# A change to a kernel

A Trainium2 kernel in Tile for eight cores. Each change is traced through the code before it is run; then its result is given, and at the end why.

## The inputs

From the reference program:

~~~python
D_MODEL = 2048
BATCH = 1
SEQ = 256
DEPTH = 2
HEAD_DIM = 128
ROPE_THETA = 10000.0
Q_BLK = 128
NSA_HEADS = 8
NSA_KV_HEADS = 2
NSA_GROUP = NSA_HEADS // NSA_KV_HEADS
CMP_LEN = 32
CMP_STRIDE = 16
SEL_LEN = 64
SEL_TOPK = 16
WIN = 512
SEL_FORCE = 1.0e4
SB_HEADS = 8
DIFF_HEADS = 8
LAMBDA_STD = 0.1
N_EVEN = (DEPTH + 1) // 2
N_ODD = DEPTH // 2
DEEPNORM_ALPHA = (2.0 * DEPTH) ** 0.25
DEEPNORM_BETA = (8.0 * DEPTH) ** -0.25
LN_EPS = 1e-5
RMS_EPS = 1e-5
A_Q = NSA_HEADS * HEAD_DIM
A_KV = NSA_KV_HEADS * HEAD_DIM
A_GATES = 3 * NSA_HEADS
B_W = SB_HEADS * HEAD_DIM
EVEN_SIZES = (A_Q, A_KV, A_KV, A_KV, A_KV, A_KV, A_KV, A_GATES, A_Q, B_W, B_W, B_W, B_W)
EVEN_IN = A_Q + 6 * A_KV + A_GATES + A_Q + 4 * B_W
EVEN_OUT = A_Q + B_W
C_W = DIFF_HEADS * 2 * HEAD_DIM
ODD_SIZES = (C_W, C_W, C_W, C_W)
ODD_IN = 4 * C_W
ODD_OUT = C_W
kernel_name = 'hybrid_nsa_stickbreak_diffattn_deepnorm'
_drawn_inputs = setup_float32
def setup_float32(seed: int = 0) -> dict:
    key = jax.random.key(0)
    k = jax.random.split(key, 24)
    nrm = lambda kk, shape, sc: jax.random.normal(kk, shape, jnp.float32) * sc
    d = HEAD_DIM
    return {
        'x': nrm(k[0], (BATCH, SEQ, D_MODEL), 1.0),
        'ev_w_in': nrm(k[1], (N_EVEN, D_MODEL, EVEN_IN), D_MODEL ** -0.5),
        'ev_pe_k': nrm(k[2], (N_EVEN, CMP_LEN, d), 0.1),
        'ev_pe_v': nrm(k[3], (N_EVEN, CMP_LEN, d), 0.1),
        'ev_w1_k': nrm(k[4], (N_EVEN, CMP_LEN * d, d), (CMP_LEN * d) ** -0.5),
        'ev_w2_k': nrm(k[5], (N_EVEN, d, d), d ** -0.5),
        'ev_w1_v': nrm(k[6], (N_EVEN, CMP_LEN * d, d), (CMP_LEN * d) ** -0.5),
        'ev_w2_v': nrm(k[7], (N_EVEN, d, d), d ** -0.5),
        'ev_w_out': nrm(k[8], (N_EVEN, EVEN_OUT, D_MODEL), EVEN_OUT ** -0.5 * DEEPNORM_BETA),
        'ev_ln_g': 1.0 + nrm(k[9], (N_EVEN, D_MODEL), 0.02),
        'ev_ln_b': nrm(k[10], (N_EVEN, D_MODEL), 0.02),
        'od_w_in': nrm(k[11], (N_ODD, D_MODEL, ODD_IN), D_MODEL ** -0.5),
        'od_lq1': nrm(k[12], (N_ODD, d), LAMBDA_STD),
        'od_lk1': nrm(k[13], (N_ODD, d), LAMBDA_STD),
        'od_lq2': nrm(k[14], (N_ODD, d), LAMBDA_STD),
        'od_lk2': nrm(k[15], (N_ODD, d), LAMBDA_STD),
        'od_gn_g': 1.0 + nrm(k[16], (N_ODD, DIFF_HEADS * 2 * d), 0.02),
        'od_w_out': nrm(k[17], (N_ODD, ODD_OUT, D_MODEL), ODD_OUT ** -0.5 * DEEPNORM_BETA),
        'od_ln_g': 1.0 + nrm(k[18], (N_ODD, D_MODEL), 0.02),
        'od_ln_b': nrm(k[19], (N_ODD, D_MODEL), 0.02),
    }
def setup_float32(seed=0):
    import zlib
    import numpy as np
    out = dict(_drawn_inputs(seed))
    spreads = {}
    factors = {'ev_pe_k': 8.0,
     'ev_pe_v': 8.0,
     'ev_w1_k': 7.295,
     'ev_w2_k': 7.713,
     'ev_ln_g': 2.714,
     'od_lq1': 3.571,
     'od_lk1': 3.935,
     'od_lq2': 5.347,
     'od_lk2': 5.36,
     'od_gn_g': 8.0,
     'od_ln_g': 2.843,
     'od_ln_b': 2.913}
    for name, (base, spread) in spreads.items():
        noise = np.random.default_rng([zlib.crc32(name.encode()), seed]).standard_normal(out[name].shape)
        drawn = base * np.exp(spread * noise) if base else spread * noise
        out[name] = __import__('jax').numpy.asarray(drawn.astype(out[name].dtype))
    for name, factor in factors.items():
        out[name] = (out[name] * factor).astype(out[name].dtype)
    return out
def setup_inputs():
    return {k: jnp.asarray(v).astype(jnp.bfloat16) for k, v in setup_float32(0).items()}
~~~

## The kernel

This version passes the check below. Parts that the changes do not touch are left out, as marked.

~~~python
import math
import numpy as np
import ml_dtypes
from concourse import mybir, bass
import concourse.tile as tile
from concourse.libnrt import PhysicalAddress, get_dma_mask_from_physical, logical_to_physical_core_id
BF = mybir.dt.bfloat16
F32 = mybir.dt.float32
AF = mybir.ActivationFunctionType
ALU = mybir.AluOpType
AX = mybir.AxisListType
GROUPS = [list(range(8))]
# ... lines 13 to 16 left out
SCALE = 128 ** -0.5
LAM_INIT = 0.8 - 0.6 * math.exp(-0.3)
# ... lines 19 to 32 left out
def _tables():
# ... lines 34 to 36 left out
    tab = np.stack([np.concatenate([np.cos(ang)] * 2, 0), np.concatenate([np.sin(ang)] * 2, 0)], 1)
    return tab.reshape(128, 512).astype(ml_dtypes.bfloat16)
def kernel(tc, ins, outs):
# ... lines 40 to 51 left out
    with tc.sbuf_pool(name="sb", bufs=1) as sb, tc.psum_pool(name="psum", bufs=8) as psp, \
            tc.sbuf_pool(name="wk", bufs=2) as wk, tc.manual_schedule(engines={PE, DVE, ACT, POOL}):
        def ps(shape=(128, 512), dt=F32):
            return psp.tile(list(shape), dt, name="ps", tag="ps")
# ... lines 56 to 59 left out
        nc.scalar.preload_act_table_set("natural_log_exp_and_others")
        consts = {}
        def C(name):
            return consts[name][:]
        def fill(name, cols, value):
            consts[name] = sb.tile([128, cols], BF, name="c_" + name)
# ... lines 66 to 72 left out
        ident = fill("ident", 128, 0.0)
        select(ident[:], ident[:], [[1, 128]], ALU.not_equal, 1.0, 0, -1)
        cs = sb.tile([128, 2, 256], BF, name="cs")
        consts["cos"], consts["sin"] = cs[:, 0, :], cs[:, 1, :]
        evw = ins["ev_w_in"][0].rearrange("(k p) c -> p k c", p=128)
        for h in range(2):
            nc.sync.dma_start(out=xn[:, 0, 1024 * h:1024 * h + 1024], in_=xin[:, 0, 1024 * h:1024 * h + 1024])
        w_kv = sb.tile([128, 16, 256], BF, name="w_kv", tag="wkv")
        for h in range(4):
            nc.sync.dma_start(out=w_kv[:, 4 * h:4 * h + 4], in_=evw[:, 4 * h:4 * h + 4, bass.ds(pid * 195 + 1024, 256)])
        w_T = sb.tile([128, 2, 16, 256], BF, name="w_T", tag="w_T")
        w_N = sb.tile([128, 16, 256], BF, name="w_N", tag="w_N")
        pair, odd = pid // 2, pid % 2
        def block(base):
            return pair * 256 + odd * (base[1] - base[0]) + base[0]
        def load_T(s, base, h):
            return nc.sync.dma_start(out=w_T[:, s, 8 * h:8 * h + 8], in_=evw[:, 8 * h:8 * h + 8, bass.ds(block(base), 256)])
# ... lines 90 to 104 left out
        lq = sb.tile([128, 4, 128], BF, name="lq")
        g2b = sb.tile([128, 2, 256], BF, name="g2b")
        wo1 = sb.tile([128, 16, 256], BF, name="wo1", tag="wkv")
        w_o = sb.tile([128, 4, 16, 256], BF, name="w_o")
        wo2 = sb.tile([128, 16, 256], BF, name="wo2", tag="xnw")
        odw = ins["od_w_in"][0].rearrange("(k p) c -> p k c", p=128)
        def loads(gate, *which):
            for d in which:
                after(d(), gate)
        def ld(out, in_):
            return lambda: nc.sync.dma_start(out=out, in_=in_)
        ld_w1 = [ld(w1[:, v], ins["ev_w1_" + nm][0].rearrange("(l p) e -> p l e", p=128)) for v, nm in enumerate("kv")]
        ld_w2 = [ld(w2[:, v], ins["ev_w2_" + nm][0]) for v, nm in enumerate("kv")]
# ... lines 118 to 124 stand in the diff
        ld_g2 = [ld(g2b[:, a, :], ins[nm][0].partition_broadcast(128)) for a, nm in enumerate(("od_ln_g", "od_ln_b"))]
        kv_mine = sb.tile([128, 2, 195], BF, name="kv_mine")
        kv_all = sb.tile([128, 2, 8, 195], BF, name="kv_all")
# ... lines 128 to 134 left out
        gz_all = sb.tile([128, 8, 2, 258], BF, name="gz_all")
# ... lines 136 to 145 left out
        RX = [sb.tile([128, 2, 256], BF, name="rx%d" % i) for i in range(3)]
        EX = [sb.tile([128, 2, 256], BF, name="ex%d" % i) for i in range(3)]
        with tc.collective(replica_groups=GROUPS, sems=20,
                           shared_outs=[b[:] for b in (kv_all, h_all, ob_all, oa_all, gz_all, st_all, o1_all0, o1_all1, bs_all, f_all, *EX)][:]) as cc:
# ... lines 150 to 153 left out
            for name, op, sign in (("mT", ALU.is_ge, 1), ("mN", ALU.is_ge, -1), ("mSB", ALU.is_gt, 1)):
# ... lines 155 to 164 left out
            nc.gpsimd.tensor_copy(identf[:], ident[:])
            pad = fill("pad", 384, 0.0)
# ... lines 167 to 173 stand in the diff
            def gather(dst, src, pat):
                sem = sems.pop(0)
                inc = cc.remote_dma_broadcast_einops(dst[:], src[:], remote_sem=sem, repeat=pat)
                cc.wait_inc(sem, inc, acquire=[dst[:]])
            def swap(i):
                sem = sems.pop(0)
                for arm in tc.SwitchCoreId([mybir.EngineType.Pool], n=512):
                    r = arm.logical % 8
                    phys = [logical_to_physical_core_id(arm.logical - r + q, arm.node_id_4, trn_type="TRN2") for q in (r, r ^ 1)]
                    tr = []
                    for q, p, lanes in ((r, phys[0], 0x00ff), (r ^ 1, phys[1], 0xff00)):
                        to = PhysicalAddress.from_phys(p)
                        tr.append(bass.RemoteDMATransfer(
                            dma_engine_mask=get_dma_mask_from_physical(phys[0], p) & lanes, srcs=[RX[i][:, q % 2, :]],
                            dsts=[bass.Dst(EX[i][:, r % 2, :], rid=to.rid, pnc=to.pnc, write_sem=sem.sem)],
                            alu_op=bass.HOSTGEN_ALU_COPY))
                    cc.remote_dma_fused(tr)
                cc.wait_inc(sem, 16, acquire=[EX[i][:]], expected_ns=1500)
            def to_rank0(t):
                parts = PARTS[t]
                half = [sems.pop(0) for _ in parts]
                for arm in tc.SwitchCoreId([mybir.EngineType.Pool], n=512):
# ... lines 196 to 201 left out
                        dma_engine_mask=masks[r], srcs=[f_mine[:, t, :]],
                        dsts=[bass.Dst(f_all[:, t, r, :], rid=to.rid, pnc=to.pnc, write_sem=sem.sem)], alu_op=bass.HOSTGEN_ALU_COPY)])
                    if r == 0:
                        for sem, (a, b) in zip(half, parts):
                            cc.wait_inc(sem, sum(bin(m).count("1") for m in masks[a:b]), acquire=[f_all[:, t, a:b]], expected_ns=1500)
            def rows(s, lo=0, hi=16, p=[None]):
                if lo == 0:
                    p[0] = ps((128, 256))
# ... lines 210 to 218 stand in the diff
                    nc.tensor.matmul(p[:, 0:128], C("ones"), C("ones"), start=True, stop=True)
            warm(20)
            xT = sb.tile([128, 16, 256], BF, name="xT", tag="xT")
            for k8 in range(2):
                for t in range(2):
                    p = ps((128, 8, 128), BF)
                    for kk in range(8):
                        k = k8 * 8 + kk
                        nc.tensor.transpose(p[:, kk, :], xn[:, t, k * 128:(k + 1) * 128], C("ident"))
                    if t == 0:
                        nc.vector.tensor_copy(xT[:, k8 * 8:(k8 + 1) * 8, t * 128:(t + 1) * 128], p[:])
                    else:
                        nc.scalar.copy(xT[:, k8 * 8:(k8 + 1) * 8, t * 128:(t + 1) * 128], p[:])
            p = [ps((128, 195)) for _ in range(2)]
# ... lines 233 to 237 left out
            done = nc.scalar.copy(kv_mine[:, 1], p[1][:])
            gather(kv_all, kv_mine, "R p t f -> S p t R f")
            with tc.manual_schedule(engines={PE, DVE, ACT, POOL}):
                kvh = nc.vector.snap(pid // 4)
                def halfT(s, p, h, js=(0, 1)):
# ... lines 243 to 250 stand in the diff
                        nc.tensor.matmul(p[:, lo:hi], a, b, start=(i == 0), stop=False)
                    nc.tensor.matmul(p[:].rearrange("p (b f) -> p b f", f=128)[:, 0:3:2, :], C("ident"),
                                     C(mask).rearrange("p (b f) -> p b f", f=128), start=False, stop=last)
                def scores(p, qT, kT):
                    masked(p, [((0, 128), qT[:, 0:128], kT[:, 0:128]), ((128, 384), qT[:, 128:256], kT[:, 0:256])], "mN")
                def neg_max(p):
                    nm = wk.tile([128, 2], F32, name="nm", bufs=8)
                    nc.vector.tensor_reduce(nm[:, 0:1], p[:, 0:128], AX.X, ALU.max, negate=True)
                    nc.vector.tensor_reduce(nm[:, 1:2], p[:, 128:384], AX.X, ALU.max, negate=True)
                    nc.vector.tensor_scalar(nm[:], nm[:], SCALE, None, ALU.mult)
                    return nm
                def probs(p, nm, sums):
                    pn = wk.tile([128, 384], F32, name="pn", bufs=2)
                    for t, (lo, hi) in enumerate(((0, 128), (128, 384))):
                        nc.scalar.activation(pn[:, lo:hi], p[:, lo:hi], AF.Exp, bias=nm[:, t:t + 1], scale=SCALE, accum_out=sums[t])
                    return pn
                def weighted(pn, w):
                    pw = wk.tile([128, 384], BF, name="pw", bufs=2)
                    for t, (lo, hi) in enumerate(((0, 128), (128, 384))):
                        nc.vector.tensor_scalar(pw[:, lo:hi], pn[:, lo:hi], w[t], None, ALU.mult)
                    return pw
                def transposed(pn):
                    p = ps((128, 384), BF)
                    for b in range(3):
                        nc.tensor.transpose(p[:, 128 * b:128 * b + 128], pn[:, 128 * b:128 * b + 128], C("ident"))
                    return p
                p0 = [ps((128, 256)) for _ in range(2)]
                for h in range(2):
                    halfT(0, p0, h)
                nc.vector.tensor_copy(RX[0][:, 0, :], p0[0][:])
                done = nc.scalar.copy(RX[0][:, 1, :], p0[1][:])
                swap(0)
                loads(done, lambda: load_N(0))
                qaT, kbT, qbT, gbt = EX[0][:, 0, :], EX[0][:, 1, :], EX[1][:, 0, :], EX[1][:, 1, :]
                p1 = [ps((128, 256)) for _ in range(2)]
# ... lines 286 to 290 left out
                for t in range(2):
                    done = nc.vector.tensor_copy(kso[:, t], kv6[:, t, 2:6:2, bass.ds(kvh * 128, 128)])
                loads(done, *ld_w1, *ld_w2)
# ... lines 294 to 297 left out
                nc.scalar.activation(gw[:], gw[:], AF.Exp, scale=-1.0)
                nc.scalar.activation(gw[:], gw[:], AF.Ln, bias=1.0)
                nc.scalar.activation(gg[:], gw[:], AF.Exp, scale=-1.0)
                halfT(1, p1, 1, (0,))
                nc.vector.tensor_copy(RX[1][:, 0, :], p1[0][:])
                pkk = ps((128, 2, 256), BF)
                for b in range(2):
                    for t in range(2):
                        nc.tensor.transpose(pkk[:, b, t * 128:(t + 1) * 128], kso[:, t, b, :], C("ident"))
                pk = [ps((128, 2, 256), BF) for _ in range(2)]
                for v in (1, 0):
                    for b in range(2):
                        for t in range(2):
                            nc.tensor.transpose(pk[v][:, b, t * 128:(t + 1) * 128], kvf[:, t, (2 * v + b) * 128:(2 * v + b + 1) * 128], C("ident"))
                psm = ps((128, 128), BF)
                nc.tensor.transpose(psm[:], small[:], C("ident"))
                kraw = sb.tile([128, 2, 256], BF, name="kraw")
                nc.scalar.copy(kraw[:], pkk[:])
                kvT = [sb.tile([128, 2, 272], BF, name="kvT%d" % v) for v in range(2)]
                nc.vector.tensor_copy(kvT[1][:, :, 0:256], pk[1][:])
                nc.scalar.copy(kvT[0][:, :, 0:256], pk[0][:])
                smT = sb.tile([128, 48], F32, name="smT")
                nc.vector.tensor_copy(smT[:, 0:42], psm[:, 0:42])
                X = sb.tile([128, 4, 15, 4], BF, name="X")
                for v in (1, 0):
                    nc.vector.tensor_tensor(
                        X[:, 2 * v:2 * v + 2],
                        kvT[v][:, :, bass.ds(pid * 4, 240)].rearrange("p b (n l) -> p b n l", l=16)[:, :, :, 0:4],
# ... lines 326 to 344 stand in the diff
                pN = [ps((128, 256)) for _ in range(2)]
                ph, psS, pz, psW = ps((128, 60)), ps((128, 384)), ps((128, 384)), ps((128, 384))
                nc.vector.tensor_tensor(u2[:, 0], pkr[:, 0], C("sin"), ALU.mult)
# ... lines 348 to 380 stand in the diff
                    nc.vector.reciprocal(den[:, b, :], den[:, b, :])
                    nc.vector.scalar_tensor_tensor(den[:, b, :], den[:, b, :], 0.5, gg[:, :, b], ALU.mult, ALU.mult)
                    return [den[:, b, t:t + 1] for t in range(2)]
                hs = sb.tile([128, 2, 15], F32, name="hs")
                hsig = sb.tile([128, 2, 15], F32, name="hsig")
                hT = sb.tile([128, 2, 15], BF, name="hT")
                for v in range(2):
                    nc.vector.tensor_reduce(hs[:, v, :], h_all[:, :, bass.ds(kvh * 15 + 30 * v, 15)].rearrange("p r n -> p n r"), AX.X, ALU.add)
# ... lines 389 to 404 stand in the diff
                kcT = sb.tile([128, 15], BF, name="kcT")
# ... lines 406 to 417 stand in the diff
                for t in range(2):
                    nc.tensor.matmul(pcs[:, t, 0:15], qaT[:, t * 128:(t + 1) * 128], kcT[:], start=True, stop=False)
                    nc.tensor.matmul(pcs[:, t, 0:15], C("ident"), C("mCN")[:, 15 * t:15 * t + 15], start=False, stop=True)
                nmc = sb.tile([128, 2], F32, name="nmc")
                nc.vector.tensor_reduce(nmc[:], pcs[:, :, 0:15], AX.X, ALU.max, negate=True)
                nc.vector.tensor_scalar(nmc[:], nmc[:], 1.0e29, SCALE, ALU.min, ALU.mult)
                pnc = sb.tile([128, 2, 15], F32, name="pnc")
                pwc = sb.tile([128, 2, 15], BF, name="pwc")
                for t in range(2):
                    nc.scalar.activation(pnc[:, t, :], pcs[:, t, 0:15], AF.Exp, bias=nmc[:, t:t + 1], scale=SCALE, accum_out=den[:, 0, t:t + 1])
# ... lines 428 to 431 left out
                nc.scalar.activation(sgbT[:], gbt, AF.Tanh, scale=0.5)
                nc.gpsimd.tensor_scalar(sgbT[:], sgbT[:], 1.0, 0.5, ALU.add, ALU.mult)
                nc.gpsimd.tensor_tensor(sgbT[:], sgbT[:], gbt, ALU.mult)
                pa = ps((128, 384))
                for i, (src, last) in enumerate(((sph, False), (spl, True))):
                    nc.tensor.matmul(pa[:, 0:256], C("tri"), src[:, 0:256], start=(i == 0), stop=False)
                    nc.tensor.matmul(pa[:, 256:384], C("tri"), src[:, 256:384], start=False, stop=False)
                    nc.tensor.matmul(pa[:, 128:256], C("negones"), src[:, 256:384], start=False, stop=last)
                nc.scalar.copy(vcn[:], pc[0:15, 128:256])
                nc.scalar.copy(ptW[:], ptW_[:])
# ... lines 442 to 446 left out
                nc.vector.tensor_tensor(asum[:], pa[:], zm[:], ALU.add)
                pct = ps((128, 256), BF)
                for t in range(2):
                    nc.tensor.transpose(pct[0:15, t * 128:(t + 1) * 128], pwc[:, t, :], C("ident"))
                pgT = ps((128, 256), BF)
                for t in range(2):
                    nc.tensor.transpose(pgT[:, t * 128:(t + 1) * 128], gat[:, t, :], C("ident"))
                pcT = sb.tile([15, 256], BF, name="pcT")
                nc.scalar.copy(pcT[:], pct[0:15, :])
                ta = wk.tile([128, 256], F32, name="sig", tag="sig", bufs=3)
                sga = sb.tile([128, 256], F32, name="sga")
# ... lines 458 to 463 stand in the diff
                    nc.tensor.matmul(poA[:, 128:256], vso[:, 1, b, :], pt[:, 256:384], start=False, stop=False)
                nc.tensor.matmul(poA[:], vcn[:], pcT[:], start=False, stop=True)
                nc.vector.tensor_tensor(oa_T[:], poA[:], sga[:], ALU.mult)
                gather(oa_all, oa_T, "R p f -> S p R f")
                nc.tensor.matmul(po[:, 0:128], vb[:, 0, :], aT[:, 0:128], start=True, stop=True)
                nc.tensor.matmul(po[:, 128:256], vb[:, 0, :], aT[:, 128:256], start=True, stop=False)
# ... lines 470 to 480 stand in the diff
                    for t in range(2):
# ... lines 482 to 489 stand in the diff
                for c in range(2):
                    nc.gpsimd.tensor_copy(gz_all[:, :, :, 256 + c], smT[:, 16 * c:16 * c + 16].rearrange("p (r j) -> p r j", j=2))
                    nc.gpsimd.tensor_copy(gown[:, c, :], smT[:, bass.ds(pid * 2 + 16 * c, 2)])
                nc.gpsimd.tensor_scalar(gal[:], gown[:], ALPHA, None, ALU.mult)
                nc.gpsimd.tensor_scalar(gnT[:], smT[:, 32:34], 0.5 * (1.0 - LAM_INIT), None, ALU.mult)
                for j in range(2):
                    nc.scalar.activation(xog[:, j, :], xoT[:, j, :], AF.Copy, scale=gown[:, 0, j:j + 1])
                nc.scalar.preload_act_table_set("natural_log_exp_and_others")
            z32 = sb.tile([128, 2, 256], F32, name="z32")
            zsq = sb.tile([128, 2, 2, 256], BF, name="zsq")
            pj = [ps((128, 256)) for _ in range(2)]
            for j in range(2):
                for k in range(8):
                    nc.tensor.matmul(pj[j][:], wo1[:, k, j * 128:(j + 1) * 128], oa_all[:, k, :], start=(k == 0), stop=False)
            for j in range(2):
                p = pj[j]
                for k in range(8):
                    nc.tensor.matmul(p[:], wo1[:, 8 + k, j * 128:(j + 1) * 128], ob_all[:, k, :], start=False, stop=(k == 7))
                nc.vector.scalar_tensor_tensor(gz[:, j, :], p[:], gown[:, 0, j:j + 1], xog[:, j, :], ALU.mult, ALU.add)
                nc.vector.tensor_tensor(z32[:, j, :], p[:], xoT[:, j, :], ALU.add)
                gather(gz_all[:, :, j, 0:256], gz[:, j, :], "R p f -> S p R f")
# ... lines 511 to 534 stand in the diff
            x1l = late[:, 1536:2048].rearrange("p (j f) -> p j f", j=2)
# ... lines 536 to 547 stand in the diff
                        nc.vector.tensor_copy(gb[:], p[:, 256:258])
                    B = wk.tile([128, hi - lo], F32, name="B", tag="tmp", bufs=8)
                    nc.vector.tensor_tensor(B[:], p[:, lo:hi], rstd[:, lo:hi], ALU.mult)
                    nc.vector.scalar_tensor_tensor(B[:], nmr[:, lo:hi], gb[:, 0:1], B[:], ALU.mult, ALU.add)
                    return B, gb
                def rope_in(p):
# ... lines 554 to 579 stand in the diff
                    nc.tensor.matmul(pS[:].rearrange("p m f -> p (m f)"), C("ones")[0:8, :], part[:], start=(i == 0), stop=(i == 1))
                stats = sb.tile([128, 8, 256], F32, name="stats", tag="w_N")
                nmu, lnv, rstd, nmr, cosr, sinr, gt0, gt1 = [stats[:, i, :] for i in range(8)]
                nc.scalar.activation(nmr[:], pS[:, 0, :], AF.Square, scale=1.0 / 2048)
                nc.vector.scalar_tensor_tensor(lnv[:], pS[:, 1, :], 1.0 / 2048, nmr[:], ALU.mult, ALU.subtract)
                nc.vector.tensor_scalar(lnv[:], lnv[:], 0.0, EPS, ALU.max, ALU.add)
                nc.scalar.activation(lnv[:], lnv[:], AF.Ln)
                nc.vector.tensor_scalar(nmu[:], pS[:, 0, :], -1.0 / 2048, None, ALU.mult)
# ... lines 588 to 619 stand in the diff
                    psc[a] = ps((128, 384))
                    scores(psc[a], qk[:, a], qk[:, 2 + a])
                def soft(a):
                    nm = wk.tile([128, 2], F32, name="nm", bufs=8)
                    pn = wk.tile([128, 384], F32, name="pn", bufs=2)
                    part = (0, 128), (128, 384)
                    for t, (lo, hi) in enumerate(part):
                        nc.vector.tensor_reduce(nm[:, t:t + 1], psc[a][:, lo:hi], AX.X, ALU.max, negate=True)
# ... lines 628 to 644 stand in the diff
                    v = wk.tile([128, 256], BF, name="vT", tag="raw", bufs=4)
                    nc.scalar.activation(v[:], B[:], AF.Identity, bias=gb[:, 1:2])
                    vT.append(v)
                pn1 = soft(1)
                value(*norm(p4))
                p5 = ps((128, 258))
                mm(p5, 5, 0)
                mm(p5, 5, 1)
                p6, p7 = ps((128, 258)), ps((128, 258))
                mm(p6, 6, 0)
                for j in range(2):
                    nc.gpsimd.tensor_tensor(z32[:, j, :], z32[:, j, :], rstd[:], ALU.mult)
                    nc.gpsimd.tensor_tensor(z32[:, j, :], z32[:, j, :], nmr[:], ALU.add)
                    nc.gpsimd.tensor_scalar(z32[:, j, :], z32[:, j, :], gal[:, 0, j:j + 1], gal[:, 1, j:j + 1], ALU.mult, ALU.add)
                    nc.gpsimd.tensor_copy(x1h[:, j, :], z32[:, j, :])
                    nc.gpsimd.tensor_tensor(x1l[:, j, :], z32[:, j, :], x1h[:, j, :], ALU.subtract)
# ... lines 661 to 663 left out
                nc.vector.scalar_tensor_tensor(dn[:, 1, :], dn[:, 1, :], lam[:, 2:3], dn[:, 0, :], ALU.mult, ALU.mult)
                pd = wk.tile([128, 384], BF, name="pw", bufs=2)
                for t, (lo, hi) in enumerate(((0, 128), (128, 384))):
                    nc.vector.scalar_tensor_tensor(pd[:, lo:hi], pn1[:, lo:hi], dn[:, 1, t:t + 1], pn0[:, lo:hi], ALU.mult, ALU.add)
                for t in range(2):
                    nc.tensor.transpose(pv[0][:, t, :], vT[0][:, t * 128:(t + 1) * 128], C("ident"))
                ptd_ = transposed(pd)
                ptd = sb.tile([128, 384], BF, name="ptd")
                value(*norm(p5))
                nc.scalar.copy(v1[:, :, 0:128], pv[0][:])
                nc.vector.tensor_copy(ptd[:], ptd_[:])
                mm(p6, 6, 1, 0, 4)
                for t in range(2):
                    nc.tensor.transpose(pv[1][:, t, :], vT[1][:, t * 128:(t + 1) * 128], C("ident"))
                nc.scalar.copy(v1[:, :, 128:256], pv[1][:])
                mm(p6, 6, 1, 4, 8)
                pos = [ps((128, 256)) for _ in range(2)]
# ... lines 681 to 683 left out
                poT = [ps((128, 256)) for _ in range(2)]
# ... lines 685 to 688 left out
                for t in range(2):
                    sq = wk.tile([128, 256], F32, name="sq", tag="tmp", bufs=8)
                    nc.scalar.activation(sq[:], pos[t][:], AF.Square, scale=1.0 / 16, accum_out=ss[:, t:t + 1])
                nc.gpsimd.tensor_tensor(ss[:], ss[:], es[:], ALU.add)
                nc.gpsimd.tensor_tensor(ss[:], ss[:], mhalf[:], ALU.pow)
                th = [wk.tile([128, 256], F32, name="th", tag="sig", bufs=3) for _ in range(2)]
                gt = [gt0, gt1]
                ogT = sb.tile([128, 256], F32, name="ogT")
                mm(p7, 7, 0)
                mm(p7, 7, 1, 0, 3)
                B, gb = norm(p6)
                half = sb.tile([128, 2], F32, name="half")
                nc.vector.tensor_scalar(half[:, 0:1], gb[:, 1:2], 0.5, None, ALU.mult)
                nc.scalar.activation(th[0][:], B[:], AF.Tanh, scale=0.5, bias=half[:, 0:1])
                nc.vector.tensor_scalar(gt[0][:], B[:], gb[:, 1:2], None, ALU.add)
                nc.vector.scalar_tensor_tensor(gt[0][:], th[0][:], 1.0, gt[0][:], ALU.add, ALU.mult)
# ... lines 705 to 713 left out
                gb = wk.tile([128, 2], F32, name="gb", tag="gb", bufs=4)
# ... lines 715 to 769 left out
~~~

## The check

Each version is built for the chip and then run in the instruction-level simulator with its race detector on. The run must end, and the outputs must be finite and agree with the reference within bounds. A version can fail by a data race, a semaphore race, a deadlock, NaN or inf, wrong values, a read of memory that it has not written, or a refusal by the build. The simulator fills memory that was never written with NaN and refuses most reads of bytes that still belong to an earlier tile. Tile gives a tile its slot at its first write; tiles of one tag take their slots in the order in which the code first writes them, while other ready work may be reordered; a deadlock over slots is found when the kernel is built.

## Change 1, to the kernel above

~~~diff
--- before.py
+++ after.py
@@ -118,7 +118,7 @@
         ld_xo = ld(xo[:], xin[:, :, bass.ds(pid * 256, 256)])
         evo = ins["ev_w_out"][0].rearrange("(k p) c -> p k c", p=128)
         odo = ins["od_w_out"][0].rearrange("(k p) c -> p k c", p=128)
-        ld_wo1 = [ld(wo1[:, 8 * h:8 * h + 8], evo[:, 8 * h:8 * h + 8]) for h in range(2)]
+        ld_wo1 = [ld(wo1[:, 4 * h:4 * h + 4], evo[:, 4 * h:4 * h + 4]) for h in range(4)]
         ld_wo2 = [ld(wo2[:, 8 * h:8 * h + 8], odo[:, 8 * h:8 * h + 8]) for h in range(2)]
         ld_o = [[ld(w_o[:, s, 8 * h:8 * h + 8], odw[:, 8 * h:8 * h + 8, bass.ds(pid * 256 + 2048 * s, 256)]) for h in range(2)] for s in range(4)]
         ld_lq = [ld(lq[:, a, :], ins[nm][0].partition_broadcast(128)) for a, nm in enumerate(("od_lq1", "od_lk1", "od_lq2", "od_lk2"))]
@@ -167,7 +167,7 @@
             nc.gpsimd.tensor_copy(pad[:, 128:256], ident[:])
             mhalf = sb.tile([128, 2], F32, name="mhalf")
             nc.gpsimd.memset(mhalf[:], -0.5)
-            gbr = sb.tile([128, 2, 256], BF, name="gbr")
+            gbr = sb.tile([128, 256], BF, name="gbr")
             R = sb.tile([128, 256], BF, name="R")
             epsc = sb.tile([128, 1], F32, name="epsc")
             nc.gpsimd.memset(epsc[:], EPS)
@@ -210,9 +210,9 @@
                 for k in range(lo, hi):
                     nc.tensor.matmul(p[0][:], gbl[:, k, :], w_o[:, s, k, :], start=(k == 0), stop=(k == 15))
             def rows_out(s, p=rows.__defaults__[2]):
-                nc.vector.tensor_copy(gbr[:, s, :], p[0][:])
+                nc.vector.tensor_copy(gbr[:], p[0][:])
                 for q in (32, 96):
-                    nc.vector.tensor_tensor(gbr[q:q + 32, s, :], p[0][q:q + 32, :], gbr[q:q + 32, s, :], ALU.subtract)
+                    nc.vector.tensor_tensor(gbr[q:q + 32, :], p[0][q:q + 32, :], gbr[q:q + 32, :], ALU.subtract)
             def warm(n, cols=256):
                 p = ps()
                 for _ in range(n):
@@ -243,8 +243,8 @@
                     for j in js:
                         for k in range(8 * h, 8 * h + 8):
                             nc.tensor.matmul(p[j][:], w_T[:, s, k, j * 128:(j + 1) * 128], xT[:, k, :], start=(k == 0), stop=(k == 15))
-                def halfN(p, h, t):
-                    for k in range(8 * h, 8 * h + 8):
+                def halfN(p, h, t, lo=0, hi=8):
+                    for k in range(8 * h + lo, 8 * h + hi):
                         nc.tensor.matmul(p[t][:], xT[:, k, t * 128:(t + 1) * 128], w_N[:, k, :], start=(k == 0), stop=(k == 15))
                 def masked(p, parts, mask, last=True):
                     for i, ((lo, hi), a, b) in enumerate(parts):
@@ -326,19 +326,19 @@
                         smT[:, 34 + 4 * v:38 + 4 * v].unsqueeze(1).unsqueeze(1).to_broadcast([128, 2, 15, 4]), ALU.add)
                 for t in range(2):
                     nc.vector.tensor_copy(vso[:, t], kv6[:, t, 3:6:2, bass.ds(kvh * 128, 128)])
+                t1 = wk.tile([128, 256], F32, name="t1", tag="tmp", bufs=8)
+                nc.vector.tensor_tensor(t1[:], qaT[:], C("cos"), ALU.mult)
+                u1 = wk.tile([128, 2, 256], F32, name="u1", bufs=1)
+                nc.gpsimd.tensor_tensor(u1[:, 0], kraw[:, 0], C("cos"), ALU.mult)
+                nc.gpsimd.tensor_tensor(u1[:, 1], kraw[:, 1], C("cos"), ALU.mult)
                 halfT(1, p1, 1, (1,))
                 done = nc.scalar.copy(RX[1][:, 1, :], p1[1][:])
                 swap(1)
                 loads(done, lambda: load_N(1))
-                t1 = wk.tile([128, 256], F32, name="t1", tag="tmp", bufs=8)
                 t2 = wk.tile([128, 256], F32, name="t2", tag="tmp", bufs=8)
-                u1 = wk.tile([128, 2, 256], F32, name="u1", bufs=1)
                 u2 = wk.tile([128, 2, 256], F32, name="u2", bufs=1)
                 qr = sb.tile([128, 256], BF, name="qr")
                 kr = sb.tile([128, 2, 256], BF, name="kr")
-                nc.gpsimd.tensor_tensor(u1[:, 0], kraw[:, 0], C("cos"), ALU.mult)
-                nc.gpsimd.tensor_tensor(t1[:], qaT[:], C("cos"), ALU.mult)
-                nc.gpsimd.tensor_tensor(u1[:, 1], kraw[:, 1], C("cos"), ALU.mult)
                 pkr, pr = ps((128, 2, 256)), ps((128, 256))
                 nc.tensor.matmul(pkr[:], C("perm"), kraw[:], start=True, stop=True)
                 nc.tensor.matmul(pr[:], C("perm"), qaT[:], start=True, stop=True)
@@ -348,33 +348,36 @@
                 nc.vector.tensor_tensor(t2[:], pr[:], C("sin"), ALU.mult)
                 nc.vector.tensor_tensor(kr[:, 0], u1[:, 0], u2[:, 0], ALU.add)
                 nc.vector.tensor_tensor(qr[:], t1[:], t2[:], ALU.add)
-                nc.vector.tensor_tensor(u2[:, 1], pkr[:, 1], C("sin"), ALU.mult)
                 halfN(pN, 0, 0)
                 for v in range(2):
                     for i in range(4):
                         nc.tensor.matmul(ph[:, 30 * v:30 * v + 30].rearrange("p (b n) -> p b n", b=2), w1[:, v, i, :], X[:, 2 * v:2 * v + 2, :, i],
                                          start=(i == 0), stop=(i == 3))
                 nc.vector.tensor_copy(h_mine[:], ph[:])
+                nc.vector.tensor_tensor(u2[:, 1], pkr[:, 1], C("sin"), ALU.mult)
                 gather(h_all, h_mine, "R p f -> S p R f")
+                masked(pz, [((0, 256), kbT[:, 0:128], qbT[:, 0:256]), ((256, 384), kbT[:, 128:256], qbT[:, 128:256])], "mSB")
+                halfN(pN, 0, 1, 0, 2)
+                scores(psS, qr, kr[:, 0])
                 nc.vector.tensor_tensor(kr[:, 1], u1[:, 1], u2[:, 1], ALU.add)
-                scores(psS, qr, kr[:, 0])
-                masked(pz, [((0, 256), kbT[:, 0:128], qbT[:, 0:256]), ((256, 384), kbT[:, 128:256], qbT[:, 128:256])], "mSB")
+                halfN(pN, 0, 1, 2, 8)
                 scores(psW, qr, kr[:, 1])
-                halfN(pN, 0, 1)
+                halfN(pN, 1, 0)
+                halfN(pN, 1, 1)
                 zc = sb.tile([128, 384], F32, name="zc")
                 zm = sb.tile([128, 384], F32, name="zm")
                 sp = sb.tile([128, 384], F32, name="sp")
                 sph = sb.tile([128, 384], BF, name="sph")
                 spl = sb.tile([128, 384], BF, name="spl")
                 den = sb.tile([128, 3, 2], F32, name="den")
-                nmS = neg_max(psS)
                 nc.scalar.copy(zm[:], pz[:])
                 done = nc.vector.tensor_scalar(zc[:], zm[:], 80.0 / SCALE, None, ALU.min)
-                loads(done, ld_wo1[0], ld_xo)
+                loads(done, *ld_wo1[0:3])
+                nmS = neg_max(psS)
+                nc.scalar.activation(zc[:], zc[:], AF.Exp, scale=SCALE)
+                nc.scalar.activation(sp[:], zc[:], AF.Ln, bias=1.0)
                 pnS = probs(psS, nmS, [den[:, 1, t:t + 1] for t in range(2)])
                 nmW = neg_max(psW)
-                nc.scalar.activation(zc[:], zc[:], AF.Exp, scale=SCALE)
-                nc.scalar.activation(sp[:], zc[:], AF.Ln, bias=1.0)
                 def weight(b):
                     if b == 0:
                         nc.vector.tensor_scalar(den[:, b, :], den[:, b, :], 1.0e-30, None, ALU.max)
@@ -389,16 +392,19 @@
                 nc.vector.tensor_scalar(hsig[:], hs[:], -80.0, None, ALU.max)
                 nc.scalar.activation(hsig[:], hsig[:], AF.Exp, scale=-1.0)
                 pnW = probs(psW, nmW, [den[:, 2, t:t + 1] for t in range(2)])
-                nc.scalar.preload_act_table_set("exp_and_others")
+                nc.vector.tensor_scalar(hsig[:], hsig[:], 1.0, None, ALU.add)
                 nc.vector.scalar_tensor_tensor(sp[:], sp[:], 1.0 / SCALE, zm[:], ALU.mult, ALU.max)
-                nc.vector.tensor_scalar(hsig[:], hsig[:], 1.0, None, ALU.add)
                 nc.gpsimd.tensor_copy(sph[:], sp[:])
                 nc.gpsimd.tensor_tensor(spl[:], sp[:], sph[:], ALU.subtract)
                 nc.vector.reciprocal(hsig[:], hsig[:])
                 wS = weight(1)
                 nc.vector.tensor_tensor(hT[:], hsig[:], hs[:], ALU.mult)
                 pwS = weighted(pnS, wS)
-                halfN(pN, 1, 0)
+                nc.scalar.copy(RX[2][:, :, 0:128], pN[0][:].rearrange("p (h f) -> p h f", h=2))
+                done = nc.vector.tensor_copy(RX[2][:, :, 128:256], pN[1][:].rearrange("p (h f) -> p h f", h=2))
+                loads(done, ld_wo1[3], ld_xo, ld_o[0][0])
+                swap(2)
+                nc.scalar.preload_act_table_set("exp_and_others")
                 pc = ps((128, 512))
                 nc.tensor.matmul(pc[:, 0:15], w2[:, 0, :], hT[:, 0, :], start=True, stop=True)
                 nc.tensor.matmul(pc[0:15, 128:256], hT[:, 1, :], w2[:, 1, :], start=True, stop=True)
@@ -406,12 +412,7 @@
                 vcn = sb.tile([15, 128], BF, name="vcn")
                 nc.vector.tensor_copy(kcT[:], pc[:, 0:15])
                 ptS_ = transposed(pwS)
-                halfN(pN, 1, 1)
                 pwW = weighted(pnW, weight(2))
-                nc.scalar.copy(RX[2][:, :, 0:128], pN[0][:].rearrange("p (h f) -> p h f", h=2))
-                done = nc.vector.tensor_copy(RX[2][:, :, 128:256], pN[1][:].rearrange("p (h f) -> p h f", h=2))
-                loads(done, ld_wo1[1], *ld_o[0])
-                swap(2)
                 vb = EX[2][:, 0, :].rearrange("p (t f) -> p t f", t=2)
                 gat = EX[2][:, 1, :].rearrange("p (t f) -> p t f", t=2)
                 pcs = pc[:, 320:352].rearrange("p (t n) -> p t n", t=2)
@@ -458,6 +459,10 @@
                 nc.scalar.activation(ta[:], pgT[:], AF.Tanh, scale=0.5)
                 nc.scalar.activation(aT[:], asum[:], AF.Exp, scale=SCALE)
                 nc.vector.scalar_tensor_tensor(sga[:], ta[:], 1.0, pgT[:], ALU.add, ALU.mult)
+                gbl = sb.tile([128, 16, 128], BF, name="gbl", tag="w_T")
+                nc.gpsimd.memset(gbl[:], 0.0)
+                for c in range(4):
+                    nc.gpsimd.tensor_copy(gbl[:, :, 32 * c], smT[:, 16 * (c // 2):16 * (c // 2) + 16])
                 po, poA = ps((128, 256)), ps((128, 256))
                 for b, pt in ((0, ptS), (1, ptW)):
                     nc.tensor.matmul(poA[:], vso[:, 0, b, :], pt[:, 0:256], start=(b == 0), stop=False)
@@ -470,11 +475,7 @@
                 nc.tensor.matmul(po[:, 128:256], vb[:, 1, :], aT[:, 256:384], start=False, stop=True)
                 done = nc.vector.tensor_tensor(ob_T[:], po[:], sgbT[:], ALU.mult)
                 gather(ob_all, ob_T, "R p f -> S p R f")
-                loads(done, *ld_o[1], *ld_lq)
-                gbl = sb.tile([128, 16, 128], BF, name="gbl", tag="w_T")
-                nc.gpsimd.memset(gbl[:], 0.0)
-                for c in range(4):
-                    nc.gpsimd.tensor_copy(gbl[:, :, 32 * c], smT[:, 16 * (c // 2):16 * (c // 2) + 16])
+                loads(done, ld_o[0][1], ld_o[1][0])
                 xoT = sb.tile([128, 2, 256], F32, name="xoT")
                 p = ps((128, 2, 256), BF)
                 for j in range(2):
@@ -482,8 +483,7 @@
                         nc.tensor.transpose(p[:, j, t * 128:(t + 1) * 128], xo[:, t, j * 128:(j + 1) * 128], C("ident"))
                 nc.scalar.activation(xoT[:], p[:], AF.Copy, scale=ALPHA)
                 xog = sb.tile([128, 2, 256], F32, name="xog")
-                rows(0)
-                rows_out(0)
+                rows(0, 0, 8)
                 gown = sb.tile([128, 2, 2], F32, name="gown")
                 gal = sb.tile([128, 2, 2], F32, name="gal")
                 gnT = sb.tile([128, 2], F32, name="gnT")
@@ -511,24 +511,15 @@
                 nc.scalar.copy(zsq[:, j, 0, :], z32[:, j, :])
                 nc.scalar.activation(zsq[:, j, 1, :], z32[:, j, :], AF.Square)
             pst = ps((128, 512))
-            rows(1, 0, 8)
+            rows(0, 8, 16)
             for j in range(2):
                 nc.tensor.matmul(pst[0:1, :], C("ones")[:, 0:1], zsq[:, j].rearrange("p m f -> p (m f)"), start=(j == 0), stop=(j == 1))
                 if j == 0:
-                    rows(1, 8, 11)
+                    warm(8)
             nc.vector.tensor_copy(st_mine[:, 0:256], pst[0:1, 0:256])
             done = nc.scalar.copy(st_mine[:, 256:512], pst[0:1, 256:512])
             gather(st_all, st_mine, "R p f -> S (R p) f")
-            loads(done, *ld_o[2], *ld_o[3], *ld_wo2, *ld_g2)
-            rows(1, 11, 16)
-            lam = sb.tile([128, 4], F32, name="lam")
-            lt = sb.tile([128, 128], F32, name="lt")
-            for c in range(2):
-                nc.vector.tensor_tensor(lt[:], lq[:, 2 * c, :], lq[:, 2 * c + 1, :], ALU.mult)
-                nc.vector.tensor_reduce(lam[:, c:c + 1], lt[:], AX.X, ALU.add)
-            nc.scalar.activation(lam[:, 0:2], lam[:, 0:2], AF.Exp)
-            nc.vector.tensor_tensor(lam[:, 2:3], lam[:, 1:2], lam[:, 0:1], ALU.subtract)
-            nc.vector.tensor_scalar(lam[:, 2:3], lam[:, 2:3], LAM_INIT, None, ALU.subtract)
+            loads(done, ld_o[1][1], *ld_lq, *ld_o[2], *ld_o[3], *ld_wo2, *ld_g2)
             late = sb.tile([128, 4096], BF, name="late", tag="xT")
             qk = late[:, 0:1024].rearrange("p (a f) -> p a f", a=4)
             x1h = late[:, 1024:1536].rearrange("p (j f) -> p j f", j=2)
@@ -536,12 +527,12 @@
             v1 = late[:, 2048:2560].rearrange("p (t f) -> p t f", t=2)
             with tc.manual_schedule(engines={PE, DVE, ACT, POOL}):
                 def mm(p, a, j, lo=0, hi=8):
-                    cols = 256 if a < 4 else 258
+                    cols = 256 if a < 2 else 258
                     for r in range(lo, hi):
                         nc.tensor.matmul(p[:, 0:cols], w_o[:, a // 2, 2 * r + j, (a % 2) * 128:(a % 2) * 128 + 128], gz_all[:, r, j, 0:cols],
-                                         start=(j == 0 and r == 0), stop=(a >= 4 and j == 1 and r == 7))
+                                         start=(j == 0 and r == 0), stop=(a >= 2 and j == 1 and r == 7))
                 def rank(p, a):
-                    nc.tensor.matmul(p[:], gbr[:, a // 2, (a % 2) * 128:(a % 2) * 128 + 128], R[:], start=False, stop=True)
+                    nc.tensor.matmul(p[:], gbr[:, a * 128:a * 128 + 128], R[:], start=False, stop=True)
                 def norm(p, lo=0, hi=256, gb=None):
                     if gb is None:
                         gb = wk.tile([128, 2], F32, name="gb", tag="gb", bufs=4)
@@ -554,26 +545,31 @@
                     raw = wk.tile([128, 256], BF, name="raw", tag="raw", bufs=4)
                     nc.scalar.copy(raw[:], p[:])
                     return raw
-                def rope_c(raw, eng):
+                def rope_k(p):
+                    B, gb = norm(p)
+                    raw = wk.tile([128, 256], BF, name="raw", tag="raw", bufs=4)
+                    nc.scalar.activation(raw[:], B[:], AF.Identity, bias=gb[:, 1:2])
+                    return raw
+                def rope_c(raw, cos):
                     B = wk.tile([128, 256], F32, name="rc", tag="tmp", bufs=8)
-                    eng.tensor_tensor(B[:], raw[:], cosr[:], ALU.mult)
+                    nc.gpsimd.tensor_tensor(B[:], raw[:], cos, ALU.mult)
                     return B
                 def rope_mm(raw):
                     p = ps((128, 256))
                     nc.tensor.matmul(p[:], C("perm"), raw[:], start=True, stop=True)
                     return p
-                def rope_out(a, B, p):
+                def rope_out(a, B, p, sin):
                     r2 = wk.tile([128, 256], F32, name="r2", tag="tmp", bufs=8)
-                    nc.vector.tensor_tensor(r2[:], p[:], sinr[:], ALU.mult)
+                    nc.vector.tensor_tensor(r2[:], p[:], sin, ALU.mult)
                     nc.vector.tensor_tensor(qk[:, a, :], B[:], r2[:], ALU.add)
                 sth = sb.tile([8, 512], BF, name="sth")
                 stl = sb.tile([8, 512], BF, name="stl")
                 nc.vector.tensor_copy(sth[:], st_all[:])
                 nc.vector.tensor_tensor(stl[:], st_all[:], sth[:], ALU.subtract)
-                rows_out(1)
-                pq0, pk0 = ps((128, 256)), ps((128, 256))
+                rows_out(0)
+                pq0, pq1 = ps((128, 256)), ps((128, 256))
                 mm(pq0, 0, 0)
-                mm(pk0, 2, 0)
+                mm(pq1, 1, 0)
                 pS = ps((128, 2, 256))
                 mm(pq0, 0, 1)
                 for i, part in enumerate((sth, stl)):
@@ -588,32 +584,18 @@
                 nc.vector.tensor_copy(R[0:64, :], nmu[0:64, :])
                 nc.scalar.activation(R[64:128, :], lnv[64:128, :], AF.Exp, scale=0.5)
                 nc.scalar.activation(rstd[:], lnv[:], AF.Exp, scale=-0.5)
-                mm(pk0, 2, 1)
-                pq1 = ps((128, 256))
-                mm(pq1, 1, 0)
-                mm(pq1, 1, 1, 0, 4)
+                mm(pq1, 1, 1)
+                pk0 = ps((128, 258))
+                mm(pk0, 2, 0)
+                mm(pk0, 2, 1, 0, 4)
                 rank(pq0, 0)
-                rank(pk0, 2)
-                mm(pq1, 1, 1, 4, 8)
                 rank(pq1, 1)
-                rq0, rk0, rq1 = [rope_in(p) for p in (pq0, pk0, pq1)]
+                mm(pk0, 2, 1, 4, 8)
+                rq0, rq1 = [rope_in(p) for p in (pq0, pq1)]
                 nc.scalar.preload_act_table_set("exp_and_others")
-                nc.vector.scalar_tensor_tensor(cosr[:], C("cos"), SCALE ** 0.5, rstd[:], ALU.mult, ALU.mult)
-                nc.vector.scalar_tensor_tensor(sinr[:], C("sin"), SCALE ** 0.5, rstd[:], ALU.mult, ALU.mult)
+                nc.vector.scalar_tensor_tensor(cosr[:], C("cos"), SCALE, rstd[:], ALU.mult, ALU.mult)
+                nc.vector.scalar_tensor_tensor(sinr[:], C("sin"), SCALE, rstd[:], ALU.mult, ALU.mult)
                 nc.vector.tensor_tensor(nmr[:], nmu[:], rstd[:], ALU.mult)
-                cq0, ck0, cq1 = [rope_c(raw, nc.gpsimd) for raw in (rq0, rk0, rq1)]
-                tq0 = rope_mm(rq0)
-                pk1 = ps((128, 256))
-                mm(pk1, 3, 0, 0, 4)
-                tk0 = rope_mm(rk0)
-                mm(pk1, 3, 0, 4, 8)
-                tq1 = rope_mm(rq1)
-                mm(pk1, 3, 1)
-                rank(pk1, 3)
-                rope_out(0, cq0, tq0)
-                rope_out(2, ck0, tk0)
-                rope_out(1, cq1, tq1)
-                rk1 = rope_in(pk1)
                 dn = sb.tile([128, 2, 2], F32, name="dn")
                 psc = [None, None]
                 def soft_mm(a):
@@ -628,17 +610,40 @@
                     for t, (lo, hi) in enumerate(part):
                         nc.scalar.activation(pn[:, lo:hi], psc[a][:, lo:hi], AF.Exp, bias=nm[:, t:t + 1], accum_out=dn[:, a, t:t + 1])
                     return pn
-                ck1 = rope_c(rk1, nc.gpsimd)
+                cq0, cq1 = [rope_c(raw, cosr[:]) for raw in (rq0, rq1)]
+                pk1 = ps((128, 258))
+                mm(pk1, 3, 0, 0, 4)
+                tq0, tq1 = [rope_mm(raw) for raw in (rq0, rq1)]
+                mm(pk1, 3, 0, 4, 8)
+                rk0 = rope_k(pk0)
+                ck0 = rope_c(rk0, C("cos"))
+                rope_out(0, cq0, tq0, sinr[:])
+                rope_out(1, cq1, tq1, sinr[:])
+                mm(pk1, 3, 1, 0, 5)
+                tk0 = rope_mm(rk0)
+                mm(pk1, 3, 1, 5, 8)
+                rope_out(2, ck0, tk0, C("sin"))
+                rk1 = rope_k(pk1)
+                ck1 = rope_c(rk1, C("cos"))
+                p4 = ps((128, 258))
+                mm(p4, 4, 0, 0, 5)
                 soft_mm(0)
-                p4 = ps((128, 258))
-                mm(p4, 4, 0, 0, 2)
+                pn0 = soft(0)
+                mm(p4, 4, 0, 5, 8)
+                mm(p4, 4, 1, 0, 1)
                 tk1 = rope_mm(rk1)
-                pn0 = soft(0)
-                rope_out(3, ck1, tk1)
-                mm(p4, 4, 0, 2, 8)
-                mm(p4, 4, 1, 0, 2)
+                rope_out(3, ck1, tk1, C("sin"))
+                mm(p4, 4, 1, 1, 6)
                 soft_mm(1)
-                mm(p4, 4, 1, 2, 8)
+                mm(p4, 4, 1, 6, 8)
+                lam = sb.tile([128, 4], F32, name="lam")
+                lt = sb.tile([128, 128], F32, name="lt")
+                for c in range(2):
+                    nc.vector.tensor_tensor(lt[:], lq[:, 2 * c, :], lq[:, 2 * c + 1, :], ALU.mult)
+                    nc.vector.tensor_reduce(lam[:, c:c + 1], lt[:], AX.X, ALU.add)
+                nc.scalar.activation(lam[:, 0:2], lam[:, 0:2], AF.Exp)
+                nc.vector.tensor_tensor(lam[:, 2:3], lam[:, 1:2], lam[:, 0:1], ALU.subtract)
+                nc.vector.tensor_scalar(lam[:, 2:3], lam[:, 2:3], LAM_INIT, None, ALU.subtract)
                 vT = []
                 pv = [ps((128, 2, 128), BF) for _ in range(2)]
                 def value(B, gb):
~~~

### Trace

1. Hunks in order.
 - `ld_wo1` becomes four quarter loads (tag `wkv`).
 - `gbr` shrinks to [128,256], and `rows_out` drops its `s` index.
 - `halfN` gains `lo, hi`.
 - `t1` and `u1` products move before `swap(1)`; `t1` moves from Pool to DVE.
 - PE order of `pz`, `pN`, `psS`, `psW` changes; both `halfN(pN, 1, ...)` move up; `nmS` follows `zc`.
 - RX[2] copies and `swap(2)` come before `pc`; the table preload follows them.
 - `gbl` (tag `w_T`) fill moves before `poA`.
 - `loads` are regrouped.
 - `rows(0)` is split at k=8; `rows(1)` goes; `warm(8)` is added.
 - The `lam` block moves late.
 - K heads (a=2,3) change from `rank` to 258-column `norm`; rope takes cos/sin arguments; q takes the whole SCALE.

2. Loads. Old: 2 slices of 8. New: h=0 gives 0:4, h=3 gives 12:16, so 16 k-blocks are covered. Issued: `*ld_wo1[0:3]`, then `ld_wo1[3]`. For `ld_o`: [0][0] after RX[2], [0][1] and [1][0] after `ob_T`, [1][1], [2], [3] after `st_mine`. `ld_xo`, `ld_lq`, `ld_wo2`, `ld_g2` each still appear once. No DMA is lost, and every read below stands after its load in the code.

3. Does a gate wait on something that needs a later load? `rows(0, 0, 8)` reads `w_o[:, 0, 0:8]`, from [0][0], gated by the RX[2] copy. `rows(0, 8, 16)` reads [0][1], gated by `ob_T`, which needs no `w_o`. `mm(pk0, 2, 1, ...)` reaches k=15 of s=1, from [1][1], gated by the `st_mine` copy, which precedes it on PE's dependency path. No cycle.

4. Early rope products. `nc.vector.tensor_tensor(t1[:], qaT[:], C("cos"), ALU.mult)` reads EX[0], filled by `swap(0)`. DVE now stalls there; can the partner's `swap(0)` depend on it? That swap sends RX[0], copied before on ACT and DVE, so no. RX[1][:,0] is also already copied on DVE. `u1` on Pool reads `kraw`, an ACT copy of `pkk` issued earlier, independent of `swap(1)`. All operands are SBUF, so Pool is legal.

5. Semaphores. `sems.pop(0)` order before: kv, swap 0, swap 1, h, swap 2, oa, ob, gz twice, st. After: the same order, since `swap(2)` still lies between h and oa. Each transfer keeps its own semaphore.

6. PSUM, first section, by first write: pkr, pr, pN0, ph, pz, pN1, psS, psW: eight tiles. Earlier ones (p1, pkk, pk, psm) have their readers issued already. The ninth, `pc`, can take pkr's slot: last reader `u2[:, 1]`, on DVE after `nc.vector.tensor_copy(h_mine[:], ph[:])`, whose matmuls are before `pc` on PE. Next, `ptS_` may use pr. pN slots come free at the RX[2] copies, which wait on nothing later on PE. No slot cycle.

7. `halfN` trips: h=0,t=1 runs k 0..1, then 2..7; h=1 runs 8..15. start falls at k=0, stop at k=15, and each k occurs once. Interleaved `scores(psS...)` is another bank, so its start flag clears no bits of pN; the Trainium skill, "PSUM", bounds the cleared region by the bank. w_N's second half comes from `load_N(1)`, gated by the p1[1] copy issued before.

8. `pz` now precedes psS on PE and needs EX[1] (`qbT`) from `swap(1)`. The ph matmuls stand before it on PE, so `h_mine` is not held behind. `swap(1)` needs RX[1] only. The RX[2] copy on ACT follows `hsig` Exp, which needs every core's h gather, itself issued before `swap(2)` on Pool. Closed.

9. Tables. Ln on `sp` runs before `preload_act_table_set("exp_and_others")`. `hsig` and pnW Exp also run before it; the set `natural_log_exp` holds exp. Tanh comes after the preload. The moved `lam` Exp runs under `exp_and_others`.

10. `gbl`. Slot `w_T` must be free: its last printed reader is `halfT(1, p1, 1, (1,))`, long past. The fill reads `smT[:, 0:32]`, written by the psm copy. Reader `rows` follows. The fill delays the oa gather on Pool but depends on nothing from it.

11. `rows` state. `rows(0, 0, 8)` has lo=0, allocates and does k 0..7 with start at 0. `rows(0, 8, 16)` keeps `p[0]`, stop at 15. `rows_out(0)` reads the same default list. Live across this: rows, pj0, pj1, pst, warm: five banks. The warm tile has no reader but is written by its own matmuls, as in `warm(20)`, with legal constant operands.

12. `gbr` content: partitions 0 and 64 hold bf16 gW and bW, 32 and 96 the residuals. `rank(pq0, 0)` and `rank(pq1, 1)` use columns 0:128 and 128:256, inside 256. No rank with a=2 or 3 remains, so the smaller shape is not overrun.

13. New K path. `cols = 256 if a < 2 else 258`; pk0 and pk1 are `ps((128, 258))`, 1032 bytes, within one bank. Who writes columns 256 and 257 of gz_all? The Pool copies in the `for c in range(2)` loop, from smT columns 16c+2r+j; k=2r+j in `w_o` matches. They are issued before any `mm`. Stop: `a >= 2 and j == 1 and r == 7`, reached by `mm(pk0, 2, 1, 4, 8)` and `mm(pk1, 3, 1, 5, 8)`.

14. Arithmetic. `norm` gives p·rstd + nmr·gW; `rope_k` adds bias `gb[:, 1:2]`=bW: the full normalized k. Is nmr ready? `nmr = nmu*rstd` is issued on DVE before `rope_k(pk0)`. q is raw with `cosr = cos·SCALE·rstd`; k uses plain cos. Product carries SCALE once, where before sqrt·sqrt gave it. Sin agrees likewise.

15. Legality: `rope_out` multiplies PSUM p by SBUF sin: one PSUM input. `rope_c` on Pool reads SBUF raw and cos. The Identity bias is [128,1] F32 in SBUF, as used in `value`.

16. PSUM, last section: rows, pj0, pj1, pst, warm, pq0, pq1, pS, pk0, pk1, tq0, tq1, tk0, p4, psc0, tk1, psc1. p4, psc0, tk1 and psc1 can take the slots of pq0 (freed by rq0), pq1, pS (freed by `nmu` and earlier) and pk0 (freed by norm), in the order in which these come free. Each freeing reader is issued before and waits on nothing later on PE.

17. `wk` tags. `tmp` (8): cq0, cq1, Bk0, ck0, three r2, Bk1, then ck1, r2(3) and B4 can reuse the slots of cq0, freed by `rope_out(0)`, cq1 and Bk0, or any other already free. `raw` (4): rq0, rq1, rk0, rk1, then vT reuses rq0 and rq1, both consumed. `gb` (4): k0, k1, 4, 5, then 6 reuses k0. No cycle.

18. Order across engines: DVE runs norm k0, rope_out 0, 1, 2, norm k1, soft(0), rope_out 3. PE runs tq0, tq1, tk0, psc0, tk1, psc1. soft(0) waits on psc0, which needs qk[0] and qk[2], both issued earlier on DVE. tk1 needs rk1 from ACT, from norm k1. Forward only.

19. `lam` is written before the first printed use, `lam[:, 2:3]` in the dn line, and reads `lq` after its loads. Its temporary names are unchanged.

20. No fault is found. The riskiest new access is the K heads' reading of gz_all columns 256:258; the Pool copies in `for c in range(2)` close it. Left-out lines hold only bodies that this change keeps. The forecast is a pass.

Verdict before the run: it passes the check (chance of passing: 88 in 100).

### Result

The version passed the check.

## Why change 1 passed

A near version read memory that it had not written, or went out of bounds:

~~~text
concourse.bass_interp.WorkerFailure: Worker process crashed during simulation: 1 (exit code 1), 2 (exit code 1), 3 (exit code 1), 5 (exit code 1), 7 (exit code 1), 8 (exit code 1)
Worker 1 raised RuntimeError: Attempt to read data for sbuf tensor kr_1497 (id: 76) accessed memory that's uninitialized
(The other workers' errors are in this exception's `raised`, and on stderr.)
~~~

From that version to this one (the hunks that bear on the fault; 14 others are left out):

~~~diff
--- before.py
+++ after.py
@@ -353,4 +360,5 @@
                 halfN(pN, 0, 1, 0, 2)
                 scores(psS, qr, kr[:, 0])
+                nc.vector.tensor_tensor(kr[:, 1], u1[:, 1], u2[:, 1], ALU.add)
                 halfN(pN, 0, 1, 2, 8)
                 scores(psW, qr, kr[:, 1])
@@ -366,5 +374,4 @@
                 done = nc.vector.tensor_scalar(zc[:], zm[:], 80.0 / SCALE, None, ALU.min)
                 loads(done, *ld_wo1[0:3])
-                nc.vector.tensor_tensor(kr[:, 1], u1[:, 1], u2[:, 1], ALU.add)
                 nmS = neg_max(psS)
                 nc.scalar.activation(zc[:], zc[:], AF.Exp, scale=SCALE)
~~~

The break could most easily come in the attention section, where `scores(psW, qr, kr[:, 1])` reads the second half of `kr`. That half has one writer, `nc.vector.tensor_tensor(kr[:, 1], u1[:, 1], u2[:, 1], ALU.add)`. Here it stands before the `psW` scores, and its inputs stand earlier still: `u1[:, 1]` on Pool, and `u2[:, 1]` right after the `h_mine` copy.

Tile's dependency tracking orders a read after writes that the code has already issued, so a producer printed later gives the read nothing to wait for.

The near version put that same line after `loads(done, *ld_wo1[0:3])`, below the `psW` scores. Its message says a read of `kr` met uninitialized memory, which fits: the bytes had no earlier write. The message does not name the instruction, but the printed lines of the near version put the `kr[:, 1]` scores above that half's only writer. In the version that passed, `kr[:, 0]` is written well before `scores(psS, qr, kr[:, 0])`. Among the printed lines that differ, only the moved add writes or reads `kr`.

The K heads' 258-column path is sound too: the Pool copies into columns 256 and 257 of `gz_all` precede every `mm`.

On a chip. No chip run of this version is shown, and a pass in the simulator leaves that open.

The trace in hindsight. The forecast was right. Steps 13 and 14 carried the new K path: 258 columns make 1032 bytes, columns 256 and 257 are written by Pool first, and `nmr` is issued before `rope_k(pk0)`; the recounts hold. The first-write orders of steps 6, 16 and 17 also recount correctly.

The trace never checked who writes `kr[:, 1]` before the `psW` scores: step 6 met only `u2[:, 1]`, and step 20 named another access as riskiest, so the place where the near version broke was left unexamined.

Step 10 rests on the last printed reader of `w_T`, and step 20 on the left-out lines holding only unchanged bodies. The pass settles both doubts for the simulator.

To carry over. When a change reorders matmuls around the vector operations that feed them, check for each operand half that its writer is printed above the read: Tile makes a read wait only for writes already issued.
